# A change to a kernel

A Trainium2 kernel in raw Bass. Each change is traced through the code before it is run; then its result is given, and at the end why.

## The inputs

From the reference program:

~~~python
D_MODEL = 1024
BATCH = 1
SEQ = 256
DEPTH = 1
GRID_W = 64
CTX_LEN = 256
RET_HEADS = 8
RET_QK_DIM = 128
RET_V_DIM = 256
RET_QK = RET_HEADS * RET_QK_DIM
RET_V = RET_HEADS * RET_V_DIM
RET_CHUNK = 128
ROPE_BASE = 10000.0
CONV_DIM = D_MODEL
CONV_WIDTH = 31
N_BRANCHES = 2
N_GROUPS = 4
EXPERTS_PER_GROUP = 8
N_EXPERTS = N_GROUPS * EXPERTS_PER_GROUP
EXPERT_TOP_K = 2
EXPERT_FF = 512
LN_EPS = 1e-5
ALPHA = (2.0 * DEPTH) ** 0.25
BETA = (8.0 * DEPTH) ** -0.25
Q_OFF = 0
K_OFF = Q_OFF + RET_QK
V_OFF = K_OFF + RET_QK
G_OFF = V_OFF + RET_V
GLU_OFF = G_OFF + RET_V
GATE_OFF = GLU_OFF + 2 * CONV_DIM
IN_COLS = GATE_OFF + N_BRANCHES * D_MODEL
EPS = 1e-6
CHUNK = 128
GM_GROUPS = 8
GM_GROUP_DIM = 64
GM_WIDTH = GM_GROUPS * GM_GROUP_DIM
WINDOW = 128
Q_HEADS = 8
KV_HEADS = 2
Q_PER_KV = Q_HEADS // KV_HEADS
HEAD_DIM = 64
ATTN_WIDTH = Q_HEADS * HEAD_DIM
KV_WIDTH = KV_HEADS * HEAD_DIM
REL_BUCKETS = 32
REL_MAX_EXACT = REL_BUCKETS // 2
REL_MAX_DIST = 128
TOP_K = 2
def setup_inputs(seed=0):
    out = dict(first_inputs(seed))
    for name, value in second_inputs(seed + 1).items():
        if name != "x":
            out[name + "_2"] = value
    return out
def setup_inputs(seed=0):
    import zlib
    import numpy as np
    out = dict(_drawn_inputs(seed))
    spreads = {}
    factors = {'b_ada': 6.688,
     'b_in': 5.553,
     'conv_dw_b': 8.0,
     'conv_ln_g': 26.888,
     'conv_ln_b': 50.034,
     'b_conv_out': 39.945,
     'b_mix_out': 13.141,
     'b_router_grp': 23.813,
     'b_router_exp': 27.188,
     'ln2_b': 2.965,
     'attn_norm_g_2': 3.647,
     'gm_v_norm_g_2': 31.41,
     'gm_b_spatial_2': 20.75,
     'attn_sinks_2': 34.176,
     'router_group_b_2': 26.672,
     'router_expert_b_2': 31.264,
     'ln1_b': 3.247,
     'ffn_norm_g_2': 8.0,
     'router_group_w_2': 3.119,
     'router_expert_w_2': 3.538,
     'expert_w_gate_2': 2.738}
    for name, (base, spread) in spreads.items():
        noise = np.random.default_rng([zlib.crc32(name.encode()), seed]).standard_normal(out[name].shape)
        drawn = base * np.exp(spread * noise) if base else spread * noise
        out[name] = __import__('jax').numpy.asarray(drawn.astype(out[name].dtype))
    for name, factor in factors.items():
        out[name] = (out[name] * factor).astype(out[name].dtype)
    return out
~~~

## The kernel

This version passes the check below. Parts that the changes do not touch are left out, as marked.

~~~python
from contextlib import ExitStack
import numpy as np
import concourse.bass as bass
from concourse import mybir
F32 = mybir.dt.float32
ALU = mybir.AluOpType
ACT = mybir.ActivationFunctionType
AX = mybir.AxisListType
P = 128
D = 1024
L = 256
DT = D // P
LT = L // P
HEADS, DV = 8, 256
# ... lines 15 to 21 stand in the diff
KSCALE = 128 ** -0.5
ALPHA = 2.0 ** 0.25
GROUPS = 4
EXPERTS = (32, 16)
MEAN_WAIT, SQUARE_WAIT, GAIN_WAIT, ATTN_WAIT = 7, 9, 24, 24
MEAN = ("conv", "ln1", "ln2")
SLOTS = 64
QH, HD = 8, 64
MASKED = -1e30
def columns(*parts):
    at, out = 0, {}
    for name, n in parts:
        out[name] = at
        at += n
    return out, at
VCOLS, NV = columns(("b_ada", 48), ("b_q", 8), ("b_k", 8), ("b_za", 8), ("b_zb", 8), ("b_gates", 16),
                    ("conv_b", 8), ("conv_g", 8), ("conv_lb", 8), ("b_conv", 8), ("b_mix", 8), ("ln1_g", 8),
                    ("ln1_b", 8), ("ln2_g", 8), ("ln2_b", 8), ("attn_g", 8), ("ffn_g", 8), ("final_g", 8),
                    ("taps", 8 * TAPS))
RCOLS, NR = columns(("decay", 16), ("rb0", 36), ("rb1", 20), ("sinks", 8), ("gm_g", 512))
# ... lines 42 to 48 stand in the diff
    def bay_of(phase):
        at[phase] += 1
        return ROUNDS[phase][(at[phase] - 1) % len(ROUNDS[phase])]
    def experts(n):
        for e in range(EXPERTS[n] - 2):
            for q in range(3):
                jobs.append(dict(src=f"moe{n}", b=3 * e + q, kind="moe", half=0, w=len(loads), i=len(jobs)))
                loads.append(dict(src=f"moe{n}", b=3 * e + q, bay=bay_of(f"moe{n}")))
    order = (("mix1", (("ada", 4, ["ada"]), ("glu", 4, ["cm8"]), ("k", 2, ["cm8", "tm8c"]),
                       ("q", 2, ["cm8"]), ("v", 4, ["tm8", "tm8c"]), ("ada", 8, ["ada"]), ("g", 4, ["tm8"]), ("gates", 4, ["cm8"]),
                       ("ret", 4, ["cm16"]), ("cout", 2, ["cm8"]), ("mix", 2, ["cm8"]))),
             ("mix2", (("u2", 1, ["cm8"]), ("v2", 1, ["tm8"]), ("q2", 1, ["cm8"]), ("kv2", 1, ["kv"]),
                       ("gates2", 4, ["cm8"]), ("pa", 1, ["cm4", "cm4"]), ("pb", 1, ["cm4", "cm4"]),
                       ("out2", 2, ["cm8"]))))
    for n, (phase, parts) in enumerate(order):
        for src, count, kinds in parts:
            first = sum(x["src"] == src for x in loads)
            for b in range(first, first + count):
                for half, kind in enumerate(kinds):
                    jobs.append(dict(src=src, b=b, kind=kind, half=half, w=len(loads), i=len(jobs), pair=dense % 2, use=dense // 2))
                    dense += 1
                loads.append(dict(src=src, b=b, bay=bay_of(phase)))
        experts(n)
    last_of = {j["w"]: j["i"] for j in jobs}
    for w, x in enumerate(loads):
        before = [v for v in range(w) if loads[v]["bay"] == x["bay"]]
        x["nth"], x["prev"] = len(before), before[-1] if before else None
    return jobs, {(j["src"], j["b"], j["half"]): j for j in jobs}, loads, last_of
def build(nc, a):
    jobs, J, loads, last_of = make_jobs()
    first_of_moe = [J[f"moe{n}", 0, 0] for n in range(2)]
    with ExitStack() as ctx:
        def sb(name, shape):
            return ctx.enter_context(nc.sbuf_tensor(name, shape, F32))
        def sem(name):
            return ctx.enter_context(nc.semaphore(name))
        ring = sb("ring", [P, RING, BLK])
        const = sb("const", [P, NC])
        vec = sb("vec", [P, NV])
        row = sb("row", [P, NR])
        wr = [sb("wr0", [P, DT, 36]), sb("wr1", [P, DT, 20])]
        hT = sb("hT", [P, DT, L])
        uT = sb("uT", [P, DT, L])
        RA = sb("RA", [P, 2 * DT, L])
        KQ = sb("KQ", [P, 2 * DT, L])
        kT, qT = KQ[:, 0:DT, :], KQ[:, DT:2 * DT, :]
        Kc = sb("Kc", [P, DT, L])
        Vc = sb("Vc", [P, 2 * DT, L])
        V = sb("V", [P, 2 * DT, L])
        biasr = sb("biasr", [P, 2, 512])
# ... lines 99 to 104 stand in the diff
        table = sb("table", [P, P])
        modT = sb("modT", [P, 2, 48])
        fold = sb("fold", [P, 5, DT])
        sT = sb("sT", [P, DT, 32])
        cin = sb("cin", [P, DT, 2])
        lgs = sb("lgs", [P, 6, 16])
        wctx = sb("wctx", [P, LT, 2, 8])
        mv = sb("mv", [P, LT, HEADS, 2])
        rstd = sb("rstd", [P, LT * HEADS])
        bst = sb("bst", [P, LT, 6])
        rs = sb("rs", [P, L])
        rt = biasr[:, :, :].rearrange("p a n -> p (a n)")
# ... lines 117 to 122 stand in the diff
        xsc = small[:, :, :].rearrange("p a n -> p (a n)")[:, 0:DT * WIDE].rearrange("p (k n) -> p k n", k=DT)
        dead = const[:, CCOLS["cos"]:CCOLS["cos"] + 2560]
        xs = dead[:, 0:512].rearrange("p (k n) -> p k n", k=DT)
        Ek = dead[:, 512:1024].rearrange("p (q n) -> p q n", q=4)
        G = dead[:, 1024:2048].rearrange("p (c t n) -> p c t n", c=4, t=LT)
        hid = dead[:, 2048:2304]
        hts = dead[:, 2304:2560].rearrange("p (c m) -> p c m", c=2)
        mw = flat(V)
        ys, S = mw[:, 0:512], mw[:, 512:768]
        Sk = mw[:, 768:1280].rearrange("p (k n) -> p k n", k=2)
        placer = mw[:, 1280:1792].rearrange("p (k n) -> p k n", k=2)
        weightr = mw[:, 1792:2304].rearrange("p (k n) -> p k n", k=2)
        diag = mw[:, 2304:3328].rearrange("p (v q n) -> p v q n", v=2, q=4)
        sg = mw[:, 3328:3584]
        slotcol = mw[:, 3712:3713]
        lgT = mw[:, 3780:4036]
        hot, rel = Phf[0:32, 512:896], Phf[0:32, 896:896 + QH]
        outside = kwf[0:QH, 512:896]
        relb = outside
        pT = ZC[:, 0:2 * QH * P]
        gu, aT, bT = conv[:, 0:4, :], conv[:, 4:8, :], Eqd
        q2, k2, v2 = RA[:, 0:4, :], RA[:, 4, :], RA[:, 5, :]
        ws = S0f.rearrange("p (g t) -> p g t", g=8)
        warm = table[:, P - 1:P]
        tab = table[:, :].bitcast(mybir.dt.int32)
        ctxT, ucT = RA[:, 0:DT], RA[:, DT:2 * DT]
        Kct = flat(Kc).rearrange("p (a n) -> p a n", a=LT)
        Vct = flat(Vc).rearrange("p (a n) -> p a n", a=LT)
        Vt = flat(V).rearrange("p (a n) -> p a n", a=LT)
        On = flat(RA).rearrange("p (a n) -> p a n", a=LT)
        adaR = rawf.rearrange("p (a n) -> p a n", a=2)
        retT, gT, mT, SQ = Vc, V, kT, qT
        raw2 = rawf.rearrange("p (a n) -> p a n", a=LT)
        PP = [ctx.enter_context(nc.psum_tensor(f"PP{i}", [P, 4, L], F32)) for i in range(2)]
        MB = [ctx.enter_context(nc.psum_tensor(f"MB{i}", [P, 2, L], F32)) for i in range(4)]
        bank = [flat(PP[i // 2])[:, 512 * (i % 2):512 * (i % 2 + 1)] for i in range(4)]
        spread = (bank[3], flat(MB[2]))
        PPt = [p[:, :, :].rearrange("p a n -> p (a n)").rearrange("p (a n) -> p a n", a=LT) for p in PP]
        relb_d = nc.dram_tensor("relb_d", [QH, P, 384], F32, kind="Internal")
        RT, end = columns(("lt", 72), ("gd", 8), ("e2", 2), ("gm", 2), ("gw", 2), ("cm", 2), ("eq", 16), ("c", 16), ("hg", 8),
                        ("ml", 16), ("m1", 2), ("m2", 2), ("h1", 16), ("h2", 16), ("w1", 2), ("w2", 2), ("tmp", 64),
                        ("A", 128), ("M", 64), ("zero", 32), ("cnt", 32), ("inc", 32), ("off", 32), ("val", 64), ("prod", 128),
                        ("pos", 4), ("ovf", 32), ("xinc", 32), ("xfirst", 32), ("adj", 32), ("t1", 32), ("ex", 8), ("win", 8),
                        ("posp", 4), ("mx", 8), ("sk", 8), ("den", 8))
        assert end <= 1024
        widths = dict(zip(list(RT), [b - c for c, b in zip(list(RT.values()), list(RT.values())[1:] + [end])]))
        def r_(name):
            return rt[:, RT[name]:RT[name] + widths[name]]
        def cst(name, n):
            return const[:, CCOLS[name]:CCOLS[name] + n]
# ... lines 173 to 175 left out
            return row[:, RCOLS[name]:RCOLS[name] + n]
        ident, ones, rotm = cst("ident", P), cst("ones", P), cst("rot", P)
        lg = lgs[:, 5, :]
        ld_c, ld_first, ld_rest, ld_x, ld_ctx, ld_wr = (sem(n) for n in ("ld_c", "ld_first", "ld_rest", "ld_x", "ld_ctx", "ld_wr"))
        w_full = [sem(f"w_full{i}") for i in range(BAYS)]
        job_done = sem("job_done")
        pair_free = [sem("pair_free0"), sem("pair_free1")]
        dve_own, act_own = sem("dve_own"), sem("act_own")
        zeroed, silu_c, ada_kept, ada_turned, u_mod, u_ready, u_second = (sem(n) for n in (
            "zeroed", "silu_c", "ada_kept", "ada_turned", "u_mod", "u_ready", "u_second"))
        lg_abs, lg_exp, lg_ready, wctx_exp = (sem(n) for n in ("lg_abs", "lg_exp", "lg_ready", "wctx_exp"))
        sig_ready, raw_rot, rope_done = sem("sig_ready"), sem("raw_rot"), sem("rope_done")
        bias_full = [sem("bias_full0"), sem("bias_full1")]
        dec_arg, dec_ready, eq_ready, k_decayed, q_decayed, s0_ps, sc_ps, s0_sb, p_sb, o_ps, o_kept, o_stat = (sem(n) for n in (
            "dec_arg", "dec_ready", "eq_ready", "k_decayed", "q_decayed", "s0_ps", "sc_ps", "s0_sb", "p_sb", "o_ps", "o_kept", "o_stat"))
        var_ready, std_ready, g_silu, ret_ready, ret_turned, ret_kept = (sem(n) for n in (
            "var_ready", "std_ready", "g_silu", "ret_ready", "ret_turned", "ret_kept"))
        mix_in, h_scaled = sem("mix_in"), sem("h_scaled")
        LN = {k: sem(f"ln_{k}") for k in ("in", "mean", "centred", "squared", "summed", "rooted", "divided", "out_a", "out_v")}
        STEPS = {"in": 2, "mean": 1, "centred": 2, "squared": 2, "summed": 1, "rooted": 1, "divided": 2, "out_a": 1, "out_v": 1}
        LN_BASE, done = {}, dict.fromkeys(STEPS, 0)
        for name in ("conv", "ln1", "ln2", "attn", "ffn", "final"):
            LN_BASE[name] = dict(done)
            for k, steps in STEPS.items():
                if (k not in ("mean", "centred") or name in MEAN) and (k, name) != ("in", "attn"):
                    done[k] += steps
        def ln_wait(eng, name, step, value):
            eng.wait_ge(LN[step], LN_BASE[name][step] + value)
        out_done = sem("out_done")
        moe = []
        for n in range(2):
            moe.append({k: sem(f"{k}{n}") for k in (
                "logits", "logits_kept", "logits_turned", "gexp_in", "eexp_in", "gexp_out", "eexp_out", "hot_ready", "ranks",
                "items_ready", "u_turned", "u_rows", "diag_ready", "bc_ps", "bc_kept", "wg_full", "wu_full",
                "wd_full", "g_ready", "gathered", "x_kept", "xs_ready", "gate_done", "up_done", "down_done",
                "sg_ready", "hid_ready", "ht_ps", "ht_ready", "y_kept", "s_ready", "scattered", "acc_done", "step")})
        b2 = {k: sem(f"b2_{k}") for k in ("ld", "relb_ps", "relb_sb", "relb_dram", "relb_full", "vvar",
                                          "vstd", "v_ready", "ws_ready", "sp_ps", "a_ready",
                                          "sc_ps", "sc_sb", "p_exp", "p_ready", "p_turned", "p_kept", "b_ps", "b_ready",
                                          "m_ready")}
        def out_wait(eng, name):
            ln_wait(eng, name, "out_a", 1)
            ln_wait(eng, name, "out_v", 1)
        def half_in(eng, name, half):
            if name == "attn":
                ln_wait(eng, "ln2", ("out_a", "out_v")[half], 1)
            else:
                ln_wait(eng, name, "in", half + 1)
        def ln_say(eng, ins, name, step, value):
# ... lines 225 to 231 stand in the diff
        def job_wait(eng, j):
            eng.wait_ge(job_done, j["i"] + 1)
        class Own:
            def __init__(self, eng, sem_):
                self.eng, self.sem, self.n = eng, sem_, 0
            def link(self, ins):
                self.n += 1
                ins.then_inc(self.sem, 1)
                self.eng.wait_ge(self.sem, self.n)
        def say(eng, ins, sem_, value):
            ins.then_inc(sem_, 1)
            eng.wait_ge(sem_, value)
        block = ctx.enter_context(nc.Block())
        @block.sync
        def _(sp):
            def load(w):
                x = loads[w]
                if x["prev"] is not None:
# ... lines 250 to 255 stand in the diff
                m, s = moe[n], a[f"w_moe{n}"]
                E, end = EXPERTS[n], first_of_moe[n]["w"] + 3 * (EXPERTS[n] - 2)
                own = tail_bays(n)
                for q in range(3):
                    sp.wait_ge(job_done, last_of[max(w for w in range(end) if loads[w]["bay"] == own[q])] + 1)
                    sp.dma_start(bays[own[q]], s[3 * (E - 2) + q]).then_inc(m[PARTS[q][0]], 16)
                sp.wait_ge(m["items_ready"], 1)
                T = sp.value_load(tab[0:1, 64:65], min_val=2, max_val=10)
                with sp.Fori(1, T) as i:
                    e = sp.value_load(tab[0:1, bass.ds(i + 72, 1)], min_val=0, max_val=E - 1)
                    for q in range(3):
                        sp.wait_ge(m[PARTS[q][1]], i)
                        sp.dma_start(bays[own[q]], s[bass.ds(3 * e + q, 1)].rearrange("a p n -> p (a n)")
                                     ).then_inc(m[PARTS[q][0]], 16)
            at = [first_of_moe[0]["w"], J["u2", 0, 0]["w"], first_of_moe[1]["w"], len(loads)]
            for w in range(at[0]):
                load(w)
            for w in range(at[0], at[1]):
                first = loads[w]["nth"] == 0
                if first and loads[w]["bay"] == 3:
                    sp.wait_ge(ret_turned, 4)
                elif first and loads[w]["bay"] == 4:
                    job_wait(sp, J["ret", 3, 0])
                elif first and loads[w]["bay"] == 5:
# ... lines 280 to 285 stand in the diff
                load(w)
            for w in range(at[2], at[3]):
                if w == at[2] + ROUNDS["moe1"].index(3):
# ... lines 289 to 294 stand in the diff
                ln_wait(sp, "final", out, 1)
                sp.dma_start(a["out"][:, 4 * half:4 * half + 4], uT[:, 4 * half:4 * half + 4, :]).then_inc(out_done, 16)
            sp.wait_ge(out_done, 32)
        @block.gpsimd
        def _(pool):
            nc.gpsimd.memset(sT[:, :, :], 0.0).then_inc(zeroed, 1)
            nc.gpsimd.memset(zpad[:, :, 0:HALO], 0.0).then_inc(zeroed, 1)
            nc.gpsimd.memset(zpad[:, :, L + HALO:L + 2 * HALO], 0.0).then_inc(zeroed, 1)
            for n in range(10):
                if n >= 2:
                    src, b = (("k", n - 2), ("v", n - 4), ("v", n - 4), ("g", n - 8))[min((n - 2) // 2, 3)]
                    j = J[src, b, 0 if src == "g" else 1]
                    pool.wait_ge(pair_free[j["pair"]], j["use"] + 1)
                pool.dma_start(biasr[:, n % 2, :], a["bias_rows"][:, n * 512:(n + 1) * 512].partition_broadcast(P)
                               ).then_inc(bias_full[n % 2], 16)
            pool.wait_ge(moe[0]["logits"], 1)
            pool.dma_start(S0f, a["ws"].rearrange("s g t -> s (g t)")).then_inc(b2["ld"], 16)
            for g in range(8):
                pool.dma_start(Phf[64 * (g % 2):64 * (g % 2) + 64, (g // 2) * P:(g // 2 + 1) * P],
                               a["gm_b"][:, g * P:(g + 1) * P].partition_broadcast(64)).then_inc(b2["ld"], 16)
            pool.dma_start(hot, a["hot"]).then_inc(b2["ld"], 16)
            pool.dma_start(rel, a["rel"]).then_inc(b2["ld"], 16)
            pool.dma_start(outside, a["outside"]).then_inc(b2["ld"], 16)
            pool.wait_ge(b2["relb_dram"], 16)
            for h in range(QH):
                pool.dma_start(RA[:, DT + h, :], bass.AP(tensor=relb_d, offset=h * P * 384 + 127, ap=[[383, P], [1, L]])
                               ).then_inc(b2["relb_full"], 16)
        @block.scalar
        def _(act):
            own = Own(act, act_own)
            act.dma_start(cin[:, :, :], a["cT"]).then_inc(ld_c, 16)
            early = CCOLS["cos"]
            act.dma_start(const[:, 0:early], a["const"][:, 0:early]).then_inc(ld_first, 16)
            act.dma_start(vec[:, :], a["vec"]).then_inc(ld_first, 16)
            act.dma_start(hT[:, :, :], a["xT"]).then_inc(ld_x, 16)
            act.wait_ge(ld_c, 16)
            act.wait_ge(zeroed, 1)
            nc.scalar.activation(sT[:, :, 0:2], cin[:, :, :], ACT.Silu).then_inc(silu_c, 1)
            job_wait(act, J["ada", 1, 0])
            act.dma_start(const[:, early:], a["const"][:, early:]).then_inc(ld_rest, 16)
            act.dma_start(row[:, :], a["rows"].partition_broadcast(P)).then_inc(ld_rest, 16)
            act.dma_start(ctxT, a["ctxT"]).then_inc(ld_ctx, 16)
            act.dma_start(wr[0][:, :, :], a["wr0"]).then_inc(ld_wr, 16)
            act.dma_start(wr[1][:, :, :], a["wr1"]).then_inc(ld_wr, 16)
            def modulate(r, tiles, src, dst):
                for t in tiles:
                    ins = nc.scalar.activation(dst[:, t, :], src[:, t, :], ACT.Identity, bias=modT[:, r, t:t + 1],
                                               scale=modT[:, r, 8 + t:9 + t])
                ins.then_inc(u_ready, 1)
            act.wait_ge(u_mod, 1)
            act.wait_ge(ld_x, 16)
            modulate(0, range(4), hT, uT)
# ... lines 347 to 452 left out
            for t in range(4):
                ins = nc.scalar.activation(uT[:, t, :], hT[:, t, :], ACT.Identity, bias=fold[:, 1, t:t + 1],
                                           scale=fold[:, 0, t:t + 1])
            ins.then_inc(LN["out_a"], 1)
            def route_and_experts(n):
                m = moe[n]
# ... lines 459 to 462 left out
                for t in range(LT):
                    act.wait_ge(m["u_turned"], t + 1)
                    ins = nc.scalar.activation(Kct[:, t, :], flat(PP[t]), ACT.Copy)
# ... lines 466 to 479 left out
                def next_window(at):
                    nc.scalar.activation(xs, xsc[:, :, bass.ds(at, SLOTS)], ACT.Copy).then_inc(m["xs_ready"], 1)
# ... lines 482 to 487 left out
                job_wait(act, J[f"moe{n}", 0, 0])
# ... lines 489 to 495 left out
                for k in range(E - 2):
                    if k:
                        job_wait(act, J[f"moe{n}", 3 * k, 0])
                        silu_gate(k, k)
                    if k == 1:
                        act.wait_ge(m["bc_ps"], 1)
                        nc.scalar.activation(placer, spread[0].rearrange("p (k n) -> p k n", k=2), ACT.Copy, scale=float(D))
                        nc.scalar.activation(weightr, spread[1].rearrange("p (k n) -> p k n", k=2), ACT.Copy, scale=float(D)
# ... lines 504 to 507 left out
                    at = act.value_load(tab[0:1, k + 1:k + 2], min_val=0, max_val=512)
                    if k < 2:
                        act.wait_ge(m["x_kept"], 6 + 2 * k)
                    job_wait(act, J[f"moe{n}", 3 * k + 1, 0])
                    next_window(at)
# ... lines 513 to 515 left out
                with act.Fori(0, T) as i:
                    act.wait_ge(m["gate_done"], i + 1)
                    silu_gate(i + (E - 2), 1)
                    at = act.value_load(tab[0:1, bass.ds(i + 97, 1)], min_val=0, max_val=512)
                    act.wait_ge(m["up_done"], i + 1)
                    next_window(at)
# ... lines 522 to 526 left out
            gains("attn", uT, lambda t: col("attn_g", t), lambda t: 0.0)
# ... lines 528 to 543 left out
            for qb in range(2):
# ... lines 545 to 550 left out
                for q in range(4 if qb else 2):
                    ins = nc.scalar.activation(pT[:, q * 512:(q + 1) * 512], flat(MB[q]), ACT.Copy)
# ... lines 553 to 556 left out
            gains("ffn", uT, lambda t: col("ffn_g", t), lambda t: 0.0)
            route_and_experts(1)
            squares("final", hT)
            gains("final", uT, lambda t: col("final_g", t), lambda t: 0.0)
        @block.tensor
        def _(pe):
            def job(j):
# ... lines 564 to 566 left out
                W, out, kind = W_of(j), PP[j["pair"]], j["kind"]
                if kind == "ada":
                    for k in range(DT):
                        at = 32 * (k % 4)
                        ins = pe.matmul(out[at:at + 32, 0:2, :].rearrange("p a n -> p (a n)"), sT[:, k, :],
                                        W[:, k * 512:(k + 1) * 512], start=k < 4, stop=k >= 4, tile_position=(0, at))
                elif kind in ("cm8", "cm4", "cm16"):
                    K = int(kind[2:])
                    X = {"cm8": {"mix": mT, "cout": conv, "out2": mT}.get(j["src"], uT), "cm16": retT,
                         "cm4": {"pa": conv[:, 4:8], "pb": Eqd}.get(j["src"])}[kind]
                    width = 4096 // K
                    for c in range(2 if K == 16 else 4):
                        at = c * P + (512 * j["half"] if K == 4 else 0)
                        for k in range(K):
                            ins = pe.matmul(out[:, c, :], W[:, k * width + at:k * width + at + P], X[:, k, :],
                                            start=k == 0, stop=k == K - 1)
                elif kind in ("tm8", "tm8c"):
                    X = ucT if kind == "tm8c" else uT
                    for t in range(LT):
                        for k in range(DT):
                            ins = pe.matmul(out[:, 2 * t:2 * t + 2, :].rearrange("p a n -> p (a n)"),
                                            X[:, k, t * P:(t + 1) * P], W[:, k * 512:(k + 1) * 512], start=k == 0,
                                            stop=k == DT - 1)
                elif kind == "kv":
                    for k in range(DT):
                        pe.matmul(out[:, 0, :], W[:, k * 256:k * 256 + P], uT[:, k, :], start=k == 0, stop=k == DT - 1)
                    for t in range(LT):
                        for k in range(DT):
                            ins = pe.matmul(out[:, 2, t * P:(t + 1) * P], uT[:, k, t * P:(t + 1) * P],
                                            W[:, k * 256 + P:(k + 1) * 256], start=k == 0, stop=k == DT - 1)
# ... lines 597 to 698 left out
            SPARE = {"ln1": flat(MB[3]), "ffn": flat(MB[3]), "ln2": bank[0], "attn": bank[0], "final": bank[0]}
# ... lines 700 to 728 left out
            mean_sums("ln1", hT)
            square_sums("ln1")
            def route_and_experts(n):
                m, E = moe[n], EXPERTS[n]
                cols = GROUPS + E
                keep_clock(GAIN_WAIT, flat(MB[3]))
                pe.wait_ge(ld_wr, 32)
                for k in range(DT):
                    if k % 4 == 0:
                        ln_wait(pe, ("ln1", "ffn")[n], ("out_a", "out_v")[k // 4], 1)
                    at = 64 * (k % 2)
                    ins = pe.matmul(MB[2][at:at + cols, 0, :], wr[n][:, k, :], uT[:, k, :], start=k < 2, stop=k >= DT - 2,
                                    tile_position=(0, at))
                ins.then_inc(m["logits"], 1)
                def turn_u(t):
                    pe.wait_ge(pair_free[t], J_uses[n][t])
                    for k in range(DT):
                        ins = pe.transpose(flat(PP[t])[:, k * P:(k + 1) * P], uT[:, k, t * P:(t + 1) * P], ident)
                    ins.then_inc(m["u_turned"], 1)
                pe.wait_ge(m["logits_kept"], 2)
                for t in range(LT):
                    ins = pe.transpose(MB[2][:, 1, t * P:(t + 1) * P], lgT[:, t * P:(t + 1) * P], ident)
                ins.then_inc(m["logits_turned"], 1)
                turn_u(0)
                turn_u(1)
                keep_clock(14, flat(MB[0]))
                pe.wait_ge(m["hot_ready"], 1)
                M, tri = r_("M"), cst("tri", P)
                pe.matmul(MB[3][:, 0, 0:E], tri, M[:, 0:E], start=True, stop=True)
                pe.matmul(MB[3][:, 0, E:2 * E], tri, M[:, E:2 * E], start=True, stop=False)
                pe.matmul(MB[3][:, 0, E:2 * E], ones, M[:, 0:E], start=False, stop=True)
                for t in range(LT):
                    ins = pe.matmul(MB[3][:, 0, 2 * E:3 * E], ones, M[:, t * E:(t + 1) * E], start=t == 0, stop=t == 1)
                ins.then_inc(m["ranks"], 1)
                def gather(c, half, out):
                    for k in range(4 * half, 4 * half + 4):
                        for t in range(LT):
                            ins = pe.matmul(out[:, (k % 4) * P:(k % 4 + 1) * P], Kct[:, t, k * P:(k + 1) * P], G[:, c, t, :],
                                            start=t == 0, stop=t == 1)
                    ins.then_inc(m["gathered"], 1)
                def scatter(ks, done=None, first=False):
                    for k in ks:
                        g = slice(SLOTS * (k // 4), SLOTS * (k // 4 + 1))
                        ins = pe.matmul(MB[k // 2][:, k % 2, :], ys[g, (k % 4) * P:(k % 4 + 1) * P], S[g, :], start=first and k % 2 == 0,
                                        stop=done == "acc_done" and k % 2 == 1, tile_position=(SLOTS * (k // 4), 0))
                        if done is not None and k in ks[-2:]:
                            ins.then_inc(m[done], 1)
                def gate_or_up(q, W, x, early=None):
                    for k in range(DT):
                        if early is not None and k % 4 == 0:
# ... lines 779 to 785 stand in the diff
                    pe.wait_ge(m["hid_ready"], k + 1)
                    for c in range(2):
                        ins = pe.transpose(bank[1][:, L + c * P:L + (c + 1) * P], hid[:, c * P:(c + 1) * P], ident)
                    ins.then_inc(m["ht_ps"], 1)
                def down(k, W):
                    pe.wait_ge(m["ht_ready"], k + 1)
                    for c in range(4):
# ... lines 793 to 799 stand in the diff
                keep_clock(15, bank[3])
                pe.wait_ge(m["g_ready"], 1)
                for half in range(2):
                    gather(0, half, spread[half])
                def gather_more(units):
                    for unit in units:
                        pe.wait_ge(m["x_kept"], unit if unit >= 6 else unit - 1)
                        if unit % 2 == 0:
                            pe.wait_ge(m["g_ready"], unit // 2 + 1)
                        gather(unit // 2, unit % 2, spread[0 if unit >= 6 else unit % 2])
                for k in range(E - 2):
                    jg, ju, jd = (J[f"moe{n}", 3 * k + q, 0] for q in range(3))
                    if k:
                        pe.wait_ge(m["xs_ready"], k)
                    w_wait(pe, jg["w"])
                    gate_or_up(0, W_of(jg), xs if k else xsc[:, :, 0:SLOTS], None if k else 1).then_inc(job_done, 1)
                    if k == 1:
                        pe.wait_ge(m["diag_ready"], 1)
                        pe.wait_ge(m["x_kept"], 6)
                        for v in range(2):
                            ins = pe.matmul(spread[v], ones, diag[:, v].rearrange("p q n -> p (q n)"), start=True, stop=True)
                        ins.then_inc(m["bc_ps"], 1)
                    w_wait(pe, ju["w"])
                    gate_or_up(1, W_of(ju), xs if k else xsc[:, :, 0:SLOTS]).then_inc(job_done, 1)
                    if k == 0:
                        gather_more((2, 3))
                        turn_hidden(k)
                        gather_more((4,))
                    else:
                        if k == 1:
                            pe.wait_ge(m["bc_kept"], 1)
                            gather_more((6,))
                        pe.wait_ge(m["y_kept"], k + 1)
                        pe.wait_ge(m["s_ready"], k)
                        scatter((0, 4, 1, 5), first=k == 1)
                        turn_hidden(k)
                        scatter((2, 6, 3, 7), "scattered", first=k == 1)
                        if k == 1:
                            gather_more((7,))
                    w_wait(pe, jd["w"])
                    down(k, W_of(jd)).then_inc(job_done, 1)
                    if k == 0:
                        gather_more((5,))
                wg, wu, wd = (bays[x] for x in tail_bays(n))
                T = pe.value_load(tab[0:1, 64:65], min_val=2, max_val=10)
                with pe.Fori(0, T) as i:
                    k = i + (E - 2)
                    pe.wait_ge(m["xs_ready"], k)
                    pe.wait_ge(m["wg_full"], i * 16 + 16)
                    gate_or_up(0, wg, xs).then_inc(m["gate_done"], 1)
# ... lines 850 to 862 left out
            for n in range(2):
                for j in jobs:
                    if j["kind"] != "moe" and j["i"] < first_of_moe[n]["i"]:
# ... lines 866 to 872 left out
            pe.matmul(flat(MB[2])[0:QH, 0:384], rel, hot, start=True, stop=True).then_inc(b2["relb_ps"], 1)
# ... lines 874 to 884 left out
            def attn_scores(qb):
# ... lines 886 to 892 left out
                for h in range(QH):
                    at = 64 * (h // 4)
                    ins = pe.matmul(flat(MB[h // per])[:, (h % per) * (512 // per):(h % per + 1) * (512 // per)],
                                    q2[at:at + 64, h % 4, qb * P:(qb + 1) * P], k2[at:at + 64, 0:(qb + 1) * P],
                                    start=True, stop=True, tile_position=(at, 0))
                ins.then_inc(b2["sc_ps"], 1)
            def attn_turn(qb):
                pe.wait_ge(b2["p_ready"], qb + 1)
                i = 0
                for h in range(QH):
                    for kb in range(0 if qb else 1, 2):
                        ins = pe.transpose(flat(MB[i // 4])[:, (i % 4) * P:(i % 4 + 1) * P], Kc[:, h, kb * P:(kb + 1) * P], ident)
                        i += 1
                ins.then_inc(b2["p_turned"], 1)
            def attn_out(qb):
                pe.wait_ge(b2["p_kept"], qb + 1)
                n = qb + 1
                for h in range(QH):
                    for kb in range(n):
                        ins = pe.matmul(flat(MB[0])[64 * (h % 2):64 * (h % 2) + 64, (h // 2) * P:(h // 2 + 1) * P],
# ... lines 913 to 937 left out
        def _(dve):
# ... lines 939 to 973 left out
            for t in range(4, DT):
                ins = V_.tensor_scalar(uT[:, t, :], hT[:, t, :], modT[:, 0, 8 + t:9 + t], modT[:, 0, t:t + 1], ALU.mult, ALU.add)
# ... lines 976 to 995 left out
            def convolve(first, last):
                for step in range(first, min(last, DT * TAPS)):
# ... lines 998 to 1169 left out
            def route(n):
                m, E = moe[n], EXPERTS[n]
# ... lines 1172 to 1219 left out
                link(V_.tensor_scalar(e_("cnt"), counts, float(D), None, ALU.mult))
# ... lines 1221 to 1223 left out
                link(V_.scalar_tensor_tensor(val, rank, float(D), e_("off").unsqueeze(1).to_broadcast([P, LT, E]), ALU.mult, ALU.add))
# ... lines 1225 to 1263 left out
                link(V_.scalar_tensor_tensor(val, rank, float(D), both("t1"), ALU.mult, ALU.add))
                link(V_.scalar_tensor_tensor(t2("tmp", E), rank, SLOTS / D, both("adj"), ALU.is_ge, ALU.mult))
# ... lines 1266 to 1278 left out
                job_wait(dve, J[f"moe{n}", 1, 0])
# ... lines 1280 to 1291 left out
                for k in range(E - 2):
                    if k:
                        job_wait(dve, J[f"moe{n}", 3 * k + 1, 0])
# ... lines 1295 to 1297 left out
                    job_wait(dve, J[f"moe{n}", 3 * k + 2, 0])
# ... lines 1299 to 1322 left out
            gains("ln1", hT, uT, lambda t: fold[:, 0, t:t + 1], lambda t: fold[:, 1, t:t + 1])
# ... lines 1324 to 1327 left out
            divide("attn", hT, uT)
            gains("attn", uT, uT, lambda t: col("attn_g", t), None)
            dve.wait_ge(b2["relb_ps"], 1)
            dve.wait_ge(b2["ld"], 16 * 12)
            say(dve, V_.tensor_tensor(relb, flat(MB[2])[0:QH, 0:384], outside, ALU.add), b2["relb_sb"], 1)
# ... lines 1333 to 1351 left out
            for q in range(2):
                bias = flat(Ph)[:, 0:512].rearrange("p (a t) -> p a t", a=4)[:, 2 * q:2 * q + 2, :]
# ... lines 1354 to 1359 left out
            for qb in range(2):
# ... lines 1361 to 1365 left out
                for q in range(QH // per):
                    h = slice(q * per, (q + 1) * per)
                    ins = V_.tensor_tensor(Kc[:, h, w0:L], flat(MB[q]).rearrange("p (a n) -> p a n", a=per),
# ... lines 1369 to 1382 left out
                say(dve, V_.tensor_copy(bT[:, :, qb * P:(qb + 1) * P], flat(MB[0]).rearrange("p (a n) -> p a n", a=4)),
# ... lines 1384 to 1403 left out
            divide("ffn", hT, uT)
            gains("ffn", uT, uT, lambda t: col("ffn_g", t), None)
            route(1)
            divide("final", hT, uT)
            gains("final", uT, uT, lambda t: col("final_g", t), None)
def blocks(w, width=512):
    K, N = w.shape
# ... lines 1411 to 1417 left out
def constants():
# ... lines 1419 to 1425 left out
    put("ones", np.full((P, P), 1.0 / D))
# ... lines 1427 to 1444 left out
    put("tri", (p[:, None] < p[None, :]) / D)
# ... lines 1446 to 1450 left out
def layout(i):
    i = {k: np.asarray(v) for k, v in i.items()}
    d = {}
    w_in, b_in = i["w_in"][0], i["b_in"][0]
    cut = np.cumsum([0, 1024, 1024, 2048, 2048, 1024, 1024, 2048])
    q, k, v, g, za, zb, gates = (slice(cut[n], cut[n + 1]) for n in range(7))
    d["w_ada"] = blocks(i["w_ada"][0])
    d["w_q"], d["w_k"], d["w_v"], d["w_g"], d["w_gates"] = (blocks(w_in[:, s]) for s in (q, k, v, g, gates))
    d["w_glu"] = blocks(np.stack([w_in[:, za].reshape(D, 4, 256), w_in[:, zb].reshape(D, 4, 256)], axis=2).reshape(D, 2 * D))
    d["w_ret"] = blocks(i["w_ret_out"][0], 256)
    d["w_cout"], d["w_mix"] = blocks(i["w_conv_out"][0]), blocks(i["w_mix_out"][0])
    vecs = [i["b_ada"][0], b_in[q], b_in[k], b_in[za], b_in[zb], b_in[gates], i["conv_dw_b"][0], i["conv_ln_g"][0],
            i["conv_ln_b"][0], i["b_conv_out"][0], i["b_mix_out"][0], i["ln1_g"][0], i["ln1_b"][0], i["ln2_g"][0],
            i["ln2_b"][0], i["attn_norm_g_2"][0], i["ffn_norm_g_2"][0], i["final_norm_g_2"]]
    taps = i["conv_dw"][0].reshape(TAPS, DT, P).transpose(2, 1, 0).reshape(P, -1)
    d["vec"] = np.concatenate([tiles(x)[:, :, 0] for x in vecs] + [taps], axis=1)
    d["rows"] = np.concatenate([i["ret_decay_fwd"][0], i["ret_decay_bwd"][0], i["b_router_grp"][0], i["b_router_exp"][0],
                                i["router_group_b_2"][0], i["router_expert_b_2"][0].ravel(), i["attn_sinks_2"][0],
                                i["gm_v_norm_g_2"][0]])[None]
    d["bias_rows"] = np.concatenate([b_in[k], b_in[v], b_in[g]])[None]
    d["wr0"] = np.concatenate([i["w_router_grp"][0], i["w_router_exp"][0]], axis=1).reshape(DT, P, 36).transpose(1, 0, 2)
    d["wr1"] = np.concatenate([i["router_group_w_2"][0], i["router_expert_w_2"][0].transpose(1, 0, 2).reshape(D, 16)],
                              axis=1).reshape(DT, P, 20).transpose(1, 0, 2)
    d["xT"], d["ctxT"] = tiles(i["x"][0]), tiles(i["ctx"][0])
    d["cT"] = np.concatenate([tiles(i["c"]), tiles(i["c_ctx"][None])], axis=2)
    for n, (x, y, z) in enumerate((("w_exp_gate", "w_exp_up", "w_exp_down"), ("expert_w_gate_2", "expert_w_up_2", "expert_w_down_2"))):
        E = EXPERTS[n]
        s = np.empty((E, 3, P, BLK), np.float32)
        s[:, 0] = i[x][0].reshape(E, DT, P, 512).transpose(0, 2, 1, 3).reshape(E, P, BLK)
        s[:, 1] = i[y][0].reshape(E, DT, P, 512).transpose(0, 2, 1, 3).reshape(E, P, BLK)
        s[:, 2] = i[z][0].reshape(E, 4, P, D).transpose(0, 2, 1, 3).reshape(E, P, BLK)
        d[f"w_moe{n}"] = s.reshape(3 * E, P, BLK)
    w2 = i["w_in_2"][0]
    d["w_u2"], d["w_v2"] = blocks(w2[:, 0:512]), blocks(w2[:, 512:1024])
    d["w_q2"] = blocks(w2[:, 1024:1536].reshape(D, 2, 4, HD).transpose(0, 2, 1, 3).reshape(D, 512))
    d["w_kv2"] = blocks(w2[:, 1536:1792], 256)
    d["w_gates2"] = blocks(w2[:, 1792:3840])
    d["w_pa"], d["w_pb"] = blocks(i["w_proj_a_2"][0], 1024), blocks(i["w_proj_b_2"][0], 1024)
    d["w_out2"] = blocks(i["w_out_2"][0])
    d["ws"] = i["gm_w_spatial_2"][0].transpose(2, 0, 1)
    d["gm_b"] = i["gm_b_spatial_2"][0].reshape(1, -1)
    d["const"] = constants()
    dist = 255 - np.arange(384)
    ok = (dist >= 0) & (dist < P)
    hot = np.zeros((32, 384), np.float32)
    hot[bucket(dist[ok]), np.arange(384)[ok]] = 1.0
    d["hot"] = hot
    d["outside"] = np.broadcast_to(np.where(ok, 0.0, MASKED).astype(np.float32), (QH, 384))
    d["rel"] = i["rel_bias_2"]
    return {k: np.ascontiguousarray(v) for k, v in d.items()}
# ... lines 1501 to 1507 stand in the diff
    build(nc, a)
    r = run_bass_kernel_spmd(nc, [{f"in_{n}": x for n, x in arrays.items()}], core_ids=[0])
    out = r.results[0]["out"]
    return np.ascontiguousarray(out.transpose(2, 1, 0)).reshape(1, L, D)
~~~

## The check

Each version is built for the chip and then run in the instruction-level simulator with its race detector on. The run must end, and the outputs must be finite and agree with the reference within bounds. A version can fail by a data race, a semaphore race, a deadlock, NaN or inf, wrong values, a read of memory that it has not written, or a refusal by the build. The simulator fills memory that was never written with NaN and refuses most reads of bytes that still belong to an earlier tile.

## Change 1, to the kernel above

~~~diff
--- before.py
+++ after.py
@@ -15,7 +15,7 @@
 TAPS = 31
 HALO = TAPS // 2
 RING = 3
-BAYS = 7
+BAYS = 8
 BLK = 4096
 LN_EPS, RMS_EPS = 1e-5, 1e-6
 A_JOB = 16
@@ -42,7 +42,7 @@
 CCOLS, NC = columns(("ident", 128), ("ones", 128), ("rot", 128), ("pick", 2), ("cos", 256), ("sin", 256), ("dpos", 512),
                     ("dneg", 512), ("ln2", 512), ("nfb", 512), ("mctx", 4), ("causal", 128), ("tri", 128), ("pcol", 1),
                     ("slot", 129), ("eps", 2))
-ROUNDS = {"mix1": (0, 1, 2), "moe0": (3, 6, 4, 1, 2, 0, 5), "mix2": (0, 1, 2, 4), "moe1": (0, 3, 6, 1, 2, 4, 5)}
+ROUNDS = {"mix1": (0, 1, 2), "moe0": (3, 6, 4, 1, 2, 0, 5, 7), "mix2": (0, 1, 2, 4), "moe1": (0, 3, 6, 1, 2, 4, 5, 7)}
 def make_jobs():
     jobs, loads, dense = [], [], 0
     at = dict.fromkeys(ROUNDS, 0)
@@ -99,6 +99,7 @@
         ZC = sb("ZC", [P, DT * (L + 2 * HALO) + DT * L])
         zpad = ZC[:, 0:DT * (L + 2 * HALO)].rearrange("p (a n) -> p a n", a=DT)
         conv = ZC[:, DT * (L + 2 * HALO):].rearrange("p (a n) -> p a n", a=DT)
+        extra = sb("extra", [P, 7 * 512])
         small = sb("small", [P, 7, 1024])
         raw, Eqd, qd, Ddec, kw, S0s, Ph = (small[:, i, :].rearrange("p (a n) -> p a n", a=4) for i in range(7))
         rawf, S0f, Phf, kwf = (small[:, i, :] for i in (0, 5, 6, 4))
@@ -117,6 +118,12 @@
         def flat(t):
             return t[:, :, :].rearrange("p a n -> p (a n)")
         bays = [ring[:, i, :] for i in range(RING)] + [flat(RA), flat(Vc), flat(KQ), ZC[:, 0:BLK]]
+        SPLIT = 7 * 512
+        bays.append((extra[:, :], flat(uT)[:, 0:BLK - SPLIT]))
+        def weights(W, at, n):
+            if isinstance(W, tuple):
+                return W[0][:, at:at + n] if at < SPLIT else W[1][:, at - SPLIT:at - SPLIT + n]
+            return W[:, at:at + n]
         def W_of(j):
             return bays[loads[j["w"]]["bay"]]
         WIDE = 512 + SLOTS
@@ -225,7 +232,7 @@
             ins.then_inc(LN[step], 1)
             ln_wait(eng, name, step, value)
         def w_wait(eng, w):
-            eng.wait_ge(w_full[loads[w]["bay"]], 16 * (loads[w]["nth"] + 1))
+            eng.wait_ge(w_full[loads[w]["bay"]], (32 if loads[w]["bay"] == 7 else 16) * (loads[w]["nth"] + 1))
         def tail_bays(n):
             order, done = ROUNDS[f"moe{n}"], 3 * (EXPERTS[n] - 2)
             return [order[(done + q) % len(order)] for q in range(3)]
@@ -250,6 +257,10 @@
                     sp.wait_ge(job_done, last_of[x["prev"]] + 1)
                 s = a["w_" + x["src"]]
                 bay = bays[x["bay"]]
+                if x["bay"] == 7:
+                    sp.dma_start(bay[0], s[x["b"], :, 0:SPLIT]).then_inc(w_full[7], 16)
+                    sp.dma_start(bay[1], s[x["b"], :, SPLIT:BLK]).then_inc(w_full[7], 16)
+                    return
                 sp.dma_start(bay[:, 0:s.shape[2]], s[x["b"]]).then_inc(w_full[x["bay"]], 16)
             PARTS = (("wg_full", "gate_done"), ("wu_full", "up_done"), ("wd_full", "down_done"))
             def last_experts(n):
@@ -280,6 +291,8 @@
                     ln_wait(sp, "ln1", "summed", 1)
                 elif first and loads[w]["bay"] == 6:
                     job_wait(sp, J["cout", 1, 0])
+                elif first and loads[w]["bay"] == 7:
+                    sp.wait_ge(moe[0]["u_turned"], 2)
                 load(w)
             last_experts(0)
             for w in range(at[1], at[2]):
@@ -289,6 +302,8 @@
                     sp.wait_ge(b2["b_ps"], 2)
                 elif w == at[2] + ROUNDS["moe1"].index(5):
                     ln_wait(sp, "ffn", "summed", 1)
+                elif w == at[2] + ROUNDS["moe1"].index(7):
+                    sp.wait_ge(moe[1]["u_turned"], 2)
                 load(w)
             last_experts(1)
             for half, out in enumerate(("out_a", "out_v")):
@@ -779,7 +794,7 @@
                             pe.wait_ge(m["x_kept"], early + k // 4)
                         for g in range(2):
                             ins = pe.matmul(bank[q][SLOTS * g:SLOTS * (g + 1), 0:L], x[:, k, :],
-                                            W[:, k * 512 + g * 256:k * 512 + (g + 1) * 256], start=k == 0,
+                                            weights(W, k * 512 + g * 256, 256), start=k == 0,
                                             stop=k == DT - 1, tile_position=(0, SLOTS * g))
                     return ins
                 def turn_hidden(k):
@@ -793,7 +808,7 @@
                         for g in range(2):
                             ins = pe.matmul(bank[2][SLOTS * g:SLOTS * (g + 1), :],
                                             hts[:, c % 2, SLOTS * (c // 2):SLOTS * (c // 2 + 1)],
-                                            W[:, c * D + g * 512:c * D + (g + 1) * 512], start=c == 0, stop=c == 3,
+                                            weights(W, c * D + g * 512, 512), start=c == 0, stop=c == 3,
                                             tile_position=(0, SLOTS * g))
                     return ins
                 pe.wait_ge(m["u_rows"], 1)
@@ -1501,7 +1516,7 @@
 def kernel(**inputs):
     import concourse.bacc as bacc
     from concourse.bass_utils import run_bass_kernel_spmd
-    nc = bacc.Bacc("TRN2", target_bir_lowering=False, num_devices=1)
+    nc = bacc.Bacc("TRN2", target_bir_lowering=False, num_devices=1, dynamic_dma_scratch_size=2048)
     arrays = layout(inputs)
     a = {n: nc.dram_tensor(f"in_{n}", x.shape, mybir.dt.from_np(x.dtype), kind="ExternalInput").ap() for n, x in arrays.items()}
     a["out"] = nc.dram_tensor("out", (P, DT, L), F32, kind="ExternalOutput").ap()
~~~

### Trace

1. The hunks, in order.
 - `BAYS = 8` adds one `w_full` semaphore.
 - `ROUNDS["moe0"]` and `["moe1"]` grow from 7 to 8 entries, ending in 7.
 - `extra` is a new SBUF tensor, [128, 3584] fp32.
 - `bays[7]` is a pair: `extra` and `flat(uT)[:, 0:512]`. `weights()` picks the piece.
 - `w_wait` counts 32 per load on bay 7.
 - `load` issues two DMAs for bay 7.
 - SP gains `u_turned >= 2` before the first bay-7 load of each expert phase.
 - `gate_or_up` and `down` slice through `weights`.
 - `dynamic_dma_scratch_size=2048` is passed to the builder.

2. Space. `extra` adds 3584 * 4 = 14336 bytes per partition. The Trainium skill's SBUF page puts the descriptor scratch at 16 KiB per partition; 16384 - 2048 = 14336 bytes come back. Growth and release are equal, so the sum of allocations against the limit is unchanged from the version that was built.

3. Is 2048 bytes enough for the Pool DMAs? A descriptor is 16 B, so a partition's share holds 128 of them. The largest unguarded burst is the eight `relb_d` loads, each 128 partitions by one run of 256. At 8 data descriptors plus one per engine, this makes 72 per side. The bias loads are paced by `pair_free`. How the builder divides the scratch is not known from the printed lines; nothing in them shows an overflow.

4. Slices of bay 7. `gate_or_up` asks for `k * 512 + g * 256`, 256 wide: k=0 gives 0 and 256; k=6, g=1 ends at 3584; k=7 starts at 3584, giving offsets 0 and 256 of the second piece. `down` asks for `c * D + g * 512`: c=3, g=0 is 3072 to 3584, and c=3, g=1 is 3584 to 4096, offset 0 of the second piece. No slice straddles, and every piece is plain SBUF, legal as a moving operand.

5. Counting on `w_full[7]`. Two DMAs of 16 make 32 per load. The second load of bay 7 waits for `job_done` of the prior user, which itself waited for the full 32. Thus the two loads' increments do not mix, and `32 * (nth + 1)` can be met only by both pieces of that load.

6. The overlay on `uT`. Is `uT` still read when the weights land? In `route_and_experts` on PE, the logits matmuls read `uT`, then `turn_u(0)` and `turn_u(1)` transpose it, each ending in `.then_inc(m["u_turned"], 1)`. Matmuls complete in program order, so count 2 covers the logits too. SP waits for it at the first bay-7 load, load 7 of the phase. Other readers in the DVE and ACT stretches are partly left out and are not judged.

7. Does that wait block SP for ever? Loads 0 to 6 of the phase are issued before it; `u_turned` depends on `logits_kept` and `pair_free`, not on load 7 or later. PE reaches both transposes before its first expert job. No cycle appears here.

8. `tail_bays` takes `order[(done + q) % len(order)]`, and `len(order)` moved from 7 to 8. For n=0, done = 3 * 30 = 90. Old: 90 % 7 = 6, giving entries 6, 0, 1, bays 5, 3, 6. New: 90 % 8 = 2, giving entries 2, 3, 4, bays 4, 1, 2. For n=1, done = 42. Old: 42 % 7 = 0, bays 0, 3, 6. New: 42 % 8 = 2, bays 6, 1, 2. Neither set contains bay 7, so the tail's plain `W` stays a single AP.

9. The first tail loads. `sp.wait_ge(job_done, last_of[max(...)] + 1)` picks the latest ordinary load of each own bay. In moe0, bay 4 was last used by load 82 (2 + 80), bay 1 by 83, bay 2 by 84. These waits cover those bays, so the entry to the tail is ordered.

10. The exit from the tail. What loads follow? `ROUNDS["mix2"]` is (0, 1, 2, 4), and after `last_experts(0)` SP runs `for w in range(at[1], at[2]): load(w)` with no other wait in the body. The old tail bays 5, 3, 6 were disjoint from that set; the new ones, 4, 1, 2, lie wholly inside it.

11. The last trip by hand, with T at its minimum of 2. SP's `Fori(1, T)` runs once, i=1. For q=1 it waits `up_done >= 1`, meaning the first tail expert's up matmul is over, then issues expert weights into bay 1. For q=2 it waits `down_done >= 1` and loads bay 2. SP leaves the loop. No wait on `gate_done`, `up_done` or `down_done` at T follows, nor on `acc_done`.

12. Next, `u2` is loaded into bay 0 and `v2` into bay 1. For `v2`, `x["prev"]` comes from the `loads` list, which does not hold the tail loads. It is moe0 load 83, expert 27's down. `sp.wait_ge(job_done, last_of[x["prev"]] + 1)` is met before PE even enters its tail loop, since all 90 ordinary jobs precede it.

13. Could some other line order `v2` behind the tail's last expert? `u2` into bay 0 waits only for load 85, also an ordinary job. The tail DMA into bay 1 signals `wu_full`, on which PE waits; SP never waits on it. Both DMAs leave the SP queue. The Trainium skill's DMA page says that two DMAs on the same queue are not ordered in their writes, and that the completion semaphore is the only ordering available. So `v2` and the last `wu` write the same 4096 columns of bay 1 with nothing between them.

14. PE's last tail trip also reads `wu = bays[1]` after `wu_full`, with `v2` writing the same bytes unordered. The same holds for `q2` on bay 2 against `wd`, and for `kv2` on bay 4 against `wg`. For larger T, the middle trips are guarded by the `i` waits, and only the last trip is exposed, always.

15. After moe1 the tail bays 6, 1, 2 are followed by no load, only by the output DMAs from `uT`, which wait for the final `out_a` and `out_v`. That end is unharmed.

16. Weighing. The bay-7 slicing, counts, space and overlay give no fault in the printed lines. The changed modulus moves moe0's tail into bays that mix2 reloads, while `load` guards them only with older jobs. The unordered writes exist on every run, as T is at least 2. Wrong values could follow, but the race detector should report the overlapping accesses first. No deadlock is expected before then. The forecast is a data race on ring bay 1, with bays 2 and 4 behind it.

Verdict before the run: it fails with a data race (chance of passing: 4 in 100).

### Result

The version failed with a data race.

~~~text
RaceCondition: Single-core race (core 0)
WRITE(ring) without proper synchronization with prior op WRITE(ring) that updates wu_full0 to 32, but this WRITE only waited on wu_full0 >= 16. Both are SDMA packets (numbered per (queue, engine) ring, over the whole run, in the order their producers registered them): prior is packets on HWDGE queue of SP (qSPDynamicHW) engines 0,1,2,3,4,5,6,7,8,9,10,11,12,13,14,15 (#145 on engine 0); current is packets on HWDGE queue of SP (qSPDynamicHW) engines 0,1,2,3,4,5,6,7,8,9,10,11,12,13,14,15 (#148 on engine 0): same ring (engine 0), but no packet from #145 up to (not including) #148 carries DMB or WB, [cut]
Prior Instruction I-371 :  SP DMACopy out=[dt.float32@ring_set+4096:[[12288, 128], [1, 4096]], R64[SP_bcreg0_lo:SP_bcreg0_hi]] in=[dt.float32@in_w_moe0_set:R[SP_tmp_369][[4096, 128], [1, 4096]], R64[SP_bcreg0_lo:SP_bcreg0_hi]] queue=qSPDynamicHW mode=Copy oob_is_err=True cce_op=AluOpType.bypass single_packet=False ant_dge_precooked=True  update:S[wu_full0]+=16
Current Instruction I-385 :  SP DMACopy wait:S[job_done]>=130 out=[dt.float32@ring_set+4096:[[12288, 128], [1, 4096]]] in=[dt.float32@in_w_v2_set:[[4096, 128], [1, 4096]]] queue=qSPDynamicHW mode=Copy oob_is_err=True cce_op=AluOpType.bypass single_packet=False ant_dge_precooked=True  update:S[w_full1]+=16
~~~

## Trying a fix

Steps 10 to 13 found it: I-371 is the tail's second `wu` load into bay 1, raising `wu_full0` to 32; I-385 is `v2`, held only by `job_done` >= 130 (46 + 83 + 1). The tail needs bays outside `mix2`'s, as before; reordering `moe0` also frees bays 2 and 4.

~~~diff
--- before.py
+++ after.py
@@ -43,5 +43,5 @@
                     ("dneg", 512), ("ln2", 512), ("nfb", 512), ("mctx", 4), ("causal", 128), ("tri", 128), ("pcol", 1),
                     ("slot", 129), ("eps", 2))
-ROUNDS = {"mix1": (0, 1, 2), "moe0": (3, 6, 4, 1, 2, 0, 5, 7), "mix2": (0, 1, 2, 4), "moe1": (0, 3, 6, 1, 2, 4, 5, 7)}
+ROUNDS = {"mix1": (0, 1, 2), "moe0": (1, 2, 5, 3, 6, 4, 0, 7), "mix2": (0, 1, 2, 4), "moe1": (0, 3, 6, 1, 2, 4, 5, 7)}
 def make_jobs():
     jobs, loads, dense = [], [], 0
~~~

Entries 2, 3 and 4 are now 5, 3, 6, the original tail bays in their original roles, and disjoint from `mix2`. Bay 7 stays last. Bay 5 is first loaded earlier, yet still behind `ln1` `summed`; no first-use wait depends on an expert load, so no deadlock appears. No count or space total moves. The remaining risk is a left-out reader of `uT` beside bay 7, or a later fault that the race hid. Chance of passing: 82 in 100.

The patched version passed the check.

The run confirms the cure in the simulator; the patched version was not run on a chip. The first `moe0` loads of bays 3, 6, 4 and 0 now stand behind bay 5's wait on `ln1` `summed`. Waits on the final tail counts in `last_experts` would be another mend, which was not run. The load and space totals stay, but counts per bay do move: bays 1 and 2 now take 12 `moe0` loads, bays 3 and 6 take 11; `w_wait` follows through `nth`.

## Why change 1 failed

The deciding rule is on the Trainium skill's DMA page: a shared queue does not order a later DMA's write behind an earlier DMA's write. Issuing the later DMA after a wait that follows from the earlier one's completion semaphore, directly or through another engine, orders the two. The earlier kernel lacked a wait after the last trip too, but its tail bays were disjoint from mix2's. A chip could be harmed: PE's last `wu` matmul can also read `v2` weights. How often is not run.

The trace in hindsight. The forecast was right. Steps 8, 11 and 12 decided it, and they hold. Steps 3 and 6 left the scratch layout and the remaining `uT` readers open. The patched version keeps the scratch size, `extra` and the `uT` overlay, so those passed in the simulator; on a chip they are not run. Step 14's further pairs, `q2` on bay 2 and `kv2` on bay 4, are not in the message; the patched version lacks both, since its moe0 tail uses bays 5, 3 and 6.

To carry over. When a rotation of buffers changes its length or order, recompute every index taken modulo its length, and check that the buffers left in use at the end of a phase are disjoint from the next phase's loads or that those loads are ordered behind their last write and last read.
